# A change to a kernel

A Trainium2 kernel in raw Bass. Each change is traced through the code before it is run; then its result is given, and at the end why.

## The inputs

From the reference program:

~~~python
D_MODEL = 1024
BATCH = 1
SEQ = 512
DEPTH = 2
CHUNK = 64
N_MIXERS = 2
N_CONV_LAYERS = (DEPTH + 1) // 2
N_SSD_LAYERS = DEPTH // 2
N_MOD = 6
EPS = 1e-6
SC_WIDTH = 3
M_EXPAND = 2
M_D_INNER = M_EXPAND * D_MODEL
M_HEAD_DIM = 64
M_N_HEADS = M_D_INNER // M_HEAD_DIM
M_N_GROUPS = 8
M_HEADS_PER_GROUP = M_N_HEADS // M_N_GROUPS
M_D_STATE = 128
M_CONV_WIDTH = 4
M_CONV_DIM = M_D_INNER + 2 * M_N_GROUPS * M_D_STATE
M_IN_DIM = M_D_INNER + M_CONV_DIM + M_N_HEADS
SSD_CHUNK = CHUNK
D_FF = -(-8 * D_MODEL // (3 * 256)) * 256
DEPTH_2 = 1
ATTN_HEAD_DIM = 64
ATTN_WIDTH = D_MODEL // 2
ATTN_HEADS = ATTN_WIDTH // ATTN_HEAD_DIM
LEFT_CHUNKS = 8
BAND = (LEFT_CHUNKS + 1) * CHUNK
REL_CLIP = 128
N_REL = 2 * REL_CLIP + 1
DN_HEAD_DIM = 128
DN_WIDTH = D_MODEL - ATTN_WIDTH
DN_HEADS = DN_WIDTH // DN_HEAD_DIM
CONV_WIDTH = 4
MIX_WIDTH = ATTN_WIDTH + DN_WIDTH
IN_PROJ_WIDTH = 3 * ATTN_WIDTH + 4 * DN_WIDTH + 2 * DN_HEADS
PEER_HEADS = 8
PEER_KEY_DIM = 256
N_KEYS = 128
def setup_inputs(seed=0):
    out = dict(first_inputs(seed))
    for name, value in second_inputs(seed + 1).items():
        if name != "x":
            out[name + "_2"] = value
    return out
def setup_inputs(seed=0):
    import zlib
    import numpy as np
    out = dict(_drawn_inputs(seed))
    spreads = {}
    factors = {'m_conv_b': 5.794,
     'm_d': 3.007,
     'm_norm_g': 21.043,
     'norm1_gain_2': 8.0,
     'attn_q_gain_2': 8.0,
     'attn_k_gain_2': 8.0,
     'attn_out_gain_2': 64.0,
     'dn_a_log_2': 3.987,
     'dn_dt_bias_2': 3.005,
     'dn_out_gain_2': 22.99,
     'norm2_gain_2': 42.302,
     'peer_query_gain_2': 41.256,
     'attn_rel_bias_2': 5.626}
    for name, (base, spread) in spreads.items():
        noise = np.random.default_rng([zlib.crc32(name.encode()), seed]).standard_normal(out[name].shape)
        drawn = base * np.exp(spread * noise) if base else spread * noise
        out[name] = jnp.asarray(drawn.astype(out[name].dtype))
    for name, factor in factors.items():
        out[name] = (out[name] * factor).astype(out[name].dtype)
    return out
~~~

## The kernel

This version passes the check below. Parts that the changes do not touch are left out, as marked.

~~~python
from contextlib import ExitStack
import concourse.bass as bass
from concourse import mybir
ALU = mybir.AluOpType
ACT = mybir.ActivationFunctionType
F32 = mybir.dt.float32
F32R = mybir.dt.float32r
U32 = mybir.dt.uint32
AX_X = mybir.AxisListType.X
D = 1024
S = 512
FF = 2816
KF = 22
EPS = 1e-6
WORDS = 53200
LOW = 15944
# ... lines 17 to 28 left out
CIDENT, CTRI, CTRIS, CBLK, CONES, CGT = 0, 1, 2, 3, 4, 5
# ... lines 30 to 36 left out
    def tick(self, key):
        self.n += 1
        self.value[key] = self.n
        return self.sem, 1
    def at(self, key):
        return self.sem, self.value.get(key, 0)
# ... lines 43 to 48 left out
    def tick(self, key, slot=0):
        self.n[slot] += 16
        self.value[key] = (self.sems[slot], self.n[slot])
        return self.sems[slot], 16
    def at(self, key):
        return self.value.get(key, (self.sems[0], 0))
# ... lines 55 to 60 left out
    def claim(self, key):
        self.no[key] = len(self.keys)
        self.keys.append(key)
        return self.items[self.no[key] % len(self.items)]
# ... lines 65 to 76 left out
    def claim(self, key, banks):
        i = self.turn.get(banks, 0)
        self.turn[banks] = i + 1
        b = banks[i % len(banks)]
        self.where[key] = (b, self.n[b])
        self.n[b] += 1
        return self.aps[b]
    def __getitem__(self, key):
        return self.aps[self.where.get(key, (0, 0))[0]]
    def vacant(self, key):
        b, n = self.where[key]
        return self.sems[b], n
    def release(self, key):
        return self.sems[self.where.get(key, (0, 0))[0]], 1
    def done(self, key):
        b, n = self.where.get(key, (0, -1))
        return self.sems[b], n + 1
class Unissued:
    def then_inc(self, sem, value):
        return self
# ... lines 97 to 99 left out
    def wait_ge(self, sem, value):
        if value > self.known.get(sem.name, 0):
            self.known[sem.name] = value
            if self.e is not None:
                self.e.wait_ge(sem, value)
    def mm(self, o, a, b, start=True, stop=True, skip=False):
        if self.e is None:
            return Unissued()
        return self.e.matmul(o, a, b, start=start, stop=stop, skip_group_check=skip)
# ... lines 109 to 112 left out
    def act(self, o, a, func, bias=0.0, scale=1.0, accum=None):
        if self.e is None:
            return Unissued()
        if accum is None:
            return self.e.activation(o, a, func, bias=bias, scale=scale)
        return self.e.activation(o, a, func, bias=bias, scale=scale, accum_out=accum)
    def tt(self, o, a, b, op):
        if self.e is None:
            return Unissued()
        return self.e.tensor_tensor(o, a, b, op)
# ... lines 123 to 128 left out
    def stt(self, o, a, s, b, op0, op1):
        if self.e is None:
            return Unissued()
        return self.e.scalar_tensor_tensor(out=o, in0=a, scalar=s, in1=b, op0=op0, op1=op1)
# ... lines 133 to 150 left out
    def dma(self, o, a):
        return Unissued() if self.e is None else self.e.dma_start(o, a)
# ... lines 153 to 157 left out
def drive(*programs):
    live = list(programs)
    while live:
        live = [g for g in live if next(g, True) is None]
def build(nc, t, out):
    ctx = ExitStack()
    with ctx:
        book = []
        new_sem = lambda name: ctx.enter_context(nc.semaphore(name))
        signal = lambda name: Signal(new_sem(name), book)
# ... lines 168 to 176 left out
        at = [0]
# ... lines 178 to 186 left out
        def take_r(n, a=None):
            if a is None:
                a = (at[0] + 7) // 8 * 8
                at[0] = a + n
                assert at[0] <= WORDS, at[0]
            views[0] += 1
            v = view(f"rounded{views[0]}", a, n, F32R)
            return v.bitcast(F32), v
# ... lines 195 to 199 left out
        tiles = lambda a, k: a.rearrange("p (k n) -> p k n", k=k)
        xT = tiles(take(4096), 8)
        raw_at = at[0]
        raw = [take(1024) for _ in range(4)]
        tmp = [take(512) for _ in range(8)]
        macc = [take(512) for _ in range(2)]
        rst = [take(512) for _ in range(2)]
        hhf, hhr = [tiles(a, 8) for a in take_r(4096, LOW)]
# ... lines 208 to 213 stand in the diff
            return col[:, a:a + n]
# ... lines 215 to 218 left out
        ones = const[:, CONES, :]
        gt_ = const[:, CGT, :]
        ps = Psum([psum[:, i, :] for i in range(8)], [new_sem(f"bank{i}_free") for i in range(8)], book)
        ga = Psum(tmp[3:6], [new_sem(f"ga{i}_free") for i in range(3)], book)
        sq = Psum(tmp[0:3], [new_sem(f"sq{i}_free") for i in range(3)], book)
# ... lines 224 to 226 left out
        PIECES, pc = [], {}
        def piece(name, src, k=8):
            pc[name] = len(PIECES)
            PIECES.append((src, k))
        def out_pieces(half, src, groups):
            for kk in range(8):
                for k0, nk in groups:
                    piece(("out", half, kk, k0), src[kk, :, k0 * 128:(k0 + nk) * 128], nk)
        FGROUPS, MGROUPS, GROUP = [(0, 8), (8, 8), (16, 6)], [(0, 8), (8, 8)], [(0, 8)]
        for kk in range(8):
# ... lines 237 to 257 stand in the diff
            for n in range(12):
                piece(("dn", f, n), t["win2"][12 + n])
            for m in range(4):
                piece(("dz", f, m), t["win2"][24 + m])
            for kk in range(8):
                piece(("wo", f, kk), t["wout2"][kk])
# ... lines 264 to 269 stand in the diff
            if p >= 2 and due < 144:
# ... lines 271 to 279 left out
        NUMBER = {x: i for i, x in enumerate(LOADS)}
        slot_of = lambda i: i % 8 if i < 16 else i % 4
        former = lambda i: i - 8 if i < 20 else i - 4
        w_in = landed("w_landed", 8)
        w_hi, w_lo, gemm = signal("w_hi"), signal("w_lo"), signal("gemm")
        ada_step, ada_mm, mod_ok = signal("ada_step"), signal("ada_mm"), signal("mod_ok")
        col_in, const_in, x_in = landed("col_landed"), landed("const_landed"), landed("x_landed")
# ... lines 287 to 302 stand in the diff
                src, k = PIECES[n]
                e.dma(raw[s][:, 0:128 * k], src).then_inc(*w_in.tick(LOADS[i], s))
            else:
                j, p = n // 4, n % 4
# ... lines 307 to 321 stand in the diff
                nxt["dve"] += 1
                kind, p = LOADS[a]
# ... lines 324 to 335 stand in the diff
            j, p = n // 4, n % 4
# ... lines 337 to 358 left out
        def dve_fin(e, j):
            o = 4 * j
            bias = cc("adab", o, 4) if j < 24 else cc("adab2", o - 96, 4)
# ... lines 362 to 370 stand in the diff
                    e.wait_ge(*ready(k0 + i))
# ... lines 372 to 377 left out
        def pe_after(e, p, banks):
            for j in FIN.get(p, ()):
                pe_fin(e, j, banks)
        def dve_after(e, p):
            for j in FIN.get(p, ()):
                dve_fin(e, j)
        hrhs = lambda k: (hhr[:, k, :], hlr[:, k, :])
        sq_ok, ln_ok, rs_ok, dve_b, h_hi, h_lo, x_ok, der_ok = [
            signal(n) for n in ("square", "rstd_log", "rstd", "scaled", "h_hi", "h_lo", "x_new", "derived")]
        y_sc = signal("y_scaled")
        shift = lambda i, k: mod[:, 24 * i + k:24 * i + k + 1]
        pre = lambda i, k: der[:, 24 * i + k:24 * i + k + 1]
        post = lambda i, k: der[:, 24 * i + 8 + k:24 * i + 9 + k]
# ... lines 391 to 394 left out
        def x_new(i, k):
            return x_ok.at((i, k))
        def dve_derived(e, i):
            g_pre = cc("ng", 16 * i, 8) if i < 4 else cc("n1" if i == 4 else "n2", 0, 8)
            for j in range(6 * i, 6 * i + 4):
                e.wait_ge(*ps.done(("mod", j)))
            e.wait_ge(*col_in.at(0))
            e.stt(der[:, 24 * i:24 * i + 8], mod[:, 24 * i + 8:24 * i + 16], 1.0, g_pre, ALU.add,
                  ALU.mult).then_inc(*der_ok.tick((i, "pre")))
# ... lines 404 to 420 left out
        def act_rstd(e, name, last, n, r, width=512):
            e.wait_ge(*sq.done(last))
            e.act(r, ps[name][:, 0:width], ACT.Ln, bias=cc("eps"), scale=1.0 / n).then_inc(*ps.release(name))
            e.wait_ge(*ps.done(name))
            e.act(r, r, ACT.Exp, scale=-0.5).then_inc(*rs_ok.tick(name))
        def pe_pre(e, i):
            o = ps.claim(("pre", i), ALL)
            e.wait_ge(*ps.vacant(("pre", i)))
            for k in range(8):
                pe_stat(e, ("pre", i, k), o, ones, k == 0, k == 7)
# ... lines 431 to 474 left out
        def pe_out(e, i, groups, rhs, ready, norm=True, behind_first=None):
# ... lines 476 to 491 left out
        def act_out(e, i, groups, made=0):
# ... lines 493 to 507 left out
        def dve_out(e, i, groups, made=0):
# ... lines 509 to 522 left out
        def pool_out(e, i):
            for kk in range(1, 7):
                key = "post", i, kk
                e.wait_ge(*sq_ok.at(key))
                if kk > 1:
                    e.wait_ge(*sq.done(("post", i, kk - 1)))
                e.tt(ysum, ysum, sq[key], ALU.add).then_inc(*sq.release(key))
        at[0] = BASE
# ... lines 531 to 582 left out
        at[0] = BASE
# ... lines 584 to 621 left out
        arhs = lambda k: (a_r[:, k, :], al_r[:, k, :])
        a_at = lambda half: lambda k: ga.done(("fg", half, k))
        at[0] = BASE
# ... lines 625 to 671 left out
            def done(ins):
                step[0] += 1
                ins.then_inc(*sig.tick((tag, "soft", step[0])))
                e.wait_ge(*sig.at((tag, "soft", step[0])))
# ... lines 676 to 1008 left out
        at[0] = hi_at
# ... lines 1010 to 1022 left out
        half_of = lambda f: slice(256 * f, 256 * f + 256)
        part = [slice(128 * j, 128 * j + 128) for j in range(4)]
        pairs = lambda a: a.rearrange("p (k n) -> p k n", k=2)
        merge = lambda a: a.rearrange("p k n -> p (k n)")
# ... lines 1027 to 1029 left out
        tail = view("tail", LOW, WORDS - LOW, F32)
        t_at = [0]
        def room(n):
            a = t_at[0]
            t_at[0] += n
            assert t_at[0] <= WORDS - LOW, t_at[0]
# ... lines 1036 to 1048 stand in the diff
        vidx = tiles(room(256).bitcast(U32), 16)
# ... lines 1050 to 1063 left out
        NRING = (WORDS - LOW - t_at[0]) // 2048
        ring_mem = [room(2048) for _ in range(NRING)]
        T = tiles(over[:, 4096:6144], 8)
# ... lines 1067 to 1075 stand in the diff
        bg_ = macc[0][:, 0:256]
# ... lines 1077 to 1081 left out
        HB, AVB, ATB, QGB, SCB, QSB = (2, 3, 4, 5, 6, 7), (2,), (3, 4), (4, 5, 6), (2, 3), (7,)
        PJB = ((0, 1, 5, 6, 7), (5, 6, 7))
        rel_in, lvl_in, key_in = landed("rel_landed"), landed("levels_landed"), landed("keys_landed", 2)
        t_h, q_ok, rel_ok, keys_ok = [
            signal(n) for n in ("h_tail", "qk_normed", "rel_masked", "keys_scaled")]
# ... lines 1087 to 1093 left out
        sc_pe, q_rs = signal("key_scores"), signal("query_rstd")
# ... lines 1095 to 1101 stand in the diff
            live = list(programs)
# ... lines 1103 to 1106 left out
        def wait_steps(n):
            for _ in range(n):
                yield
        def some(steps, n):
            for _ in range(n):
                next(steps, None)
        def pe_plain(e, p, o, rhs, ready=None):
# ... lines 1114 to 1119 left out
            ins.then_inc(*gemm.tick(p))
        def pe_pair_stat(e, key, o, mat, start, stop):
            e.wait_ge(*sq_ok.at(key))
            e.mm(o, mat, sq[key][:, 0:256], start, False)
# ... lines 1124 to 1130 stand in the diff
            o = ps.claim(key, HB)
# ... lines 1132 to 1136 left out
        def act_norm(e, i, f):
            for s in range(8):
# ... lines 1139 to 1145 left out
                for k in range(4 * (s - 6), 4 * (s - 6) + 4) if s >= 6 else ():
# ... lines 1147 to 1193 stand in the diff
                    e.wait_ge(*der_ok.at((i, "pre")))
                    e.wait_ge(*x_half(i, f, k))
                    e.wait_ge(*rs_ok.at(("tn", i, f)))
# ... lines 1197 to 1478 left out
        def dve_dnp(e, f):
            for s in range(18):
# ... lines 1481 to 1490 left out
                if 0 <= d < 12:
                    key = "dn", f, d
                    b, y = ga[key], dn_at(d)
                    w = lambda tap: col[:, COL["dcw"] + 12 * tap + d:COL["dcw"] + 12 * tap + d + 1]
# ... lines 1495 to 1502 stand in the diff
                        if f:
                            e.stt(y[:, 0:n], halo[:, d, 3 - n:3], w(tap), y[:, 0:n], ALU.mult, ALU.add).then_inc(
# ... lines 1505 to 1614 left out
        def dve_invert(e, c):
# ... lines 1616 to 1637 left out
            e.wait_ge(*ps.done(("kk", c)))
# ... lines 1639 to 1645 stand in the diff
            e.tt(v4(Db), each(ident), v4(Xb), ALU.subtract).then_inc(*i_dve.tick((c, "D")))
# ... lines 1647 to 1776 left out
        def dve_wo(e, f):
            if f == 0:
                dve_derived_post(e, 4)
            for s in range(9):
                if s:
                    key = "wo", f, s - 1
# ... lines 1783 to 1789 stand in the diff
            for s in range(20):
# ... lines 1791 to 1817 left out
        def act_pq(e, f):
            for s in range(20):
                n = s - 1
                if 0 <= n < 16:
# ... lines 1822 to 1830 left out
                    e.act(b[:, 0:256], ps[key][:, 0:256], ACT.Copy).then_inc(*ps.release(key))
                n = s - 3
                if 0 <= n < 16 and n % 2:
# ... lines 1834 to 1840 stand in the diff
                    q = qrs[:, 16 * f:16 * f + 16]
                    e.act(q, q, ACT.Ln).then_inc(*ln_ok.tick(("qs", f)))
# ... lines 1843 to 1885 left out
        def act_topk(e, c):
            yield from wait_steps(32)
            e.wait_ge(*k_dve.at((c, "gate_in")))
            e.act(gates[c % 2], gates[c % 2], ACT.Exp).then_inc(*k_gate.tick(c))
# ... lines 1890 to 1896 stand in the diff
                for h in (2 * q, 2 * q + 1):
# ... lines 1898 to 1924 left out
            e.tt(g3, g3, sm8[:, 8:16].unsqueeze(2).broadcast_to([128, 8, 16]), ALU.mult).then_inc(*gate_ok.tick(c))
            yield
# ... lines 1927 to 1933 stand in the diff
                e.wait_ge(*k_dve.at((c, "ranked", 4 * q + 3)))
                e.copy(merge(vif[:, 4 * q:4 * q + 4, :]), merge(vidx[:, 4 * q:4 * q + 4, :])).then_inc(*k_dve.tick((c, "vif", q)))
# ... lines 1936 to 1952 left out
            if u:
                e.stt(ea[:, own], ea[:, own], 128.0, taf[:, own], ALU.mult, ALU.add).then_inc(*k_dve.tick((c, "ea", q)))
                e.wait_ge(*k_dve.at((c, "ea", q)))
                if c > 1:
# ... lines 1957 to 1991 stand in the diff
                           both(wait_steps(RANK_AT), first(ranks, 14 if f else 12, 2)))
# ... lines 1993 to 1999 stand in the diff
# ... lines 2000 to 2013 left out
        def both(a, b):
            yield from a
            yield from b
        GROUPS = 128 // GG
# ... lines 2018 to 2026 stand in the diff
                turn_of = [LAST] + turn_of
            slot_no.append(turn_of[0])
            turn_of = turn_of[1:] + turn_of[:1]
# ... lines 2030 to 2032 left out
# ... lines 2033 to 2041 stand in the diff
        stored = landed("stored", 2)
        def pool_gather(e):
# ... lines 2044 to 2049 stand in the diff
                    e.wait_ge(*idx_ok.at((2, 3)))
                if prev[n] is not None:
                    e.wait_ge(*added(prev[n]))
# ... lines 2053 to 2127 left out
        def dve_finish(e, c):
# ... lines 2129 to 2138 left out
            for u in range(2):
# ... lines 2140 to 2142 left out
                e.tt(f, ps["xo", c, u], f, ALU.add).then_inc(*ps.release(("xo", c, u)))
        def store(e, c):
            for u in range(2):
# ... lines 2146 to 2152 stand in the diff
                if i < EARLY:
# ... lines 2154 to 2172 stand in the diff
                if g and grp == 0:
                    pe_finish(e, c - 1)
            pe_add(e, *ALL_GROUPS[-1])
# ... lines 2176 to 2182 stand in the diff
                    ranks = iter(()) if c == 3 else ranked[c + 1]
                    late = act_tok(e, 3) if c == 2 else iter(())
                act_gate(e, c, grp)
# ... lines 2186 to 2197 stand in the diff
                    ranks = iter(()) if c == 3 else ranked[c + 1]
                    late = wait_steps(3) if c == 2 else iter(())
                dve_dots(e, c, grp)
                if g:
# ... lines 2202 to 2209 stand in the diff
        def sp_program(e):
# ... lines 2211 to 2216 left out
        def pe_program(e):
# ... lines 2218 to 2225 left out
            pe_pre(e, 2)
# ... lines 2227 to 2235 stand in the diff
            e.dma(col, t["cols"]).then_inc(*col_in.tick(0))
            e.dma(const.rearrange("p a n -> p (a n)"), t["consts"]).then_inc(*const_in.tick(0))
            e.dma(xT.rearrange("p k n -> p (k n)"), t["xT"]).then_inc(*x_in.tick(0))
# ... lines 2239 to 2248 left out
            act_dt(e)
# ... lines 2250 to 2258 stand in the diff
        def dve_program(e):
# ... lines 2260 to 2275 left out
            dve_pre(e, 2)
# ... lines 2277 to 2286 stand in the diff
        def pool_program(e):
# ... lines 2288 to 2296 stand in the diff
            for x in book:
# ... lines 2298 to 2318 left out
def _layout(inputs):
    import numpy as np
    g = {k: np.asarray(v) for k, v in inputs.items()}
    def slabs(w, width=128):
        k, n = w.shape
        return np.ascontiguousarray(
            w.reshape(k // 128, 128, n // width, width).transpose(2, 1, 0, 3).reshape(n // width, 128, -1))
# ... lines 2326 to 2336 left out
    a["mxbc"] = slabs(np.concatenate([w[:, 4096:5120], w[:, 5120:6144], w[:, 2048:4096]], axis=1))
# ... lines 2338 to 2351 stand in the diff
    ba[:, 0:4] = w[:, 3584:3588]
# ... lines 2353 to 2391 left out
    def stack(ms):
        return np.ascontiguousarray(np.stack(ms, 1).reshape(128, -1).astype(np.float32))
# ... lines 2394 to 2411 left out
~~~

## The check

Each version is built for the chip and then run in the instruction-level simulator with its race detector on. The run must end, and the outputs must be finite and agree with the reference within bounds. A version can fail by a data race, a semaphore race, a deadlock, NaN or inf, wrong values, a read of memory that it has not written, or a refusal by the build. The simulator fills memory that was never written with NaN and refuses most reads of bytes that still belong to an earlier tile.

## Change 1, to the kernel above

~~~diff
--- before.py
+++ after.py
@@ -208,6 +208,11 @@
         hlf, hlr = [tiles(a, 8) for a in take_r(4096, LOW + 4096)]
         yT = tiles(h_mem[:, 0:4096], 8)
         w_f, w_r = take_r(6144, LOW + 8192)
+        h2f, h2r = [tiles(a, 8) for a in take_r(2048, LOW)]
+        l2f, l2r = [tiles(a, 8) for a in take_r(2048, LOW + 2048)]
+        a2f, a2r = [tiles(a, 2) for a in take_r(1024, LOW + 4096)]
+        b2f, b2r = [tiles(a, 2) for a in take_r(1024, LOW + 5120)]
+        w1_f, w1_r = take_r(6144, LOW + 6144)
         raw_first = raw + [h_mem[:, 4096 + 1024 * i:5120 + 1024 * i] for i in range(4)]
         def cc(name, i=0, n=1):
             a = COL[name] + i
@@ -237,21 +242,29 @@
             for part in range(3):
                 piece(("conv", kk, part), t["ain"][8 * part + kk])
         out_pieces(0, t["aout"], GROUP)
-        def ffn_pieces(layer, half):
-            for kk in range(KF):
-                for part in range(2):
-                    piece(("ffn", half, kk, part), t["fin"][layer, 2 * kk + part])
-            out_pieces(half, t["fout"][layer], FGROUPS)
-        ffn_pieces(0, 1)
+        for kk in range(KF):
+            for part in range(2):
+                piece(("ffn", 1, kk, part), t["fin"][0, 2 * kk + part])
+        out_pieces(1, t["fout"], FGROUPS)
         piece("dt", t["mdt"])
         for n in range(32):
             piece(("xbc", n), t["mxbc"][n])
         for kk in range(16):
             piece(("z", kk), t["mz"][kk])
         out_pieces(2, t["mout"], MGROUPS)
-        ffn_pieces(1, 3)
-        NSPLIT = len(PIECES)
+        HALF = []
+        for j in range(KF // 2):
+            HALF += [("gate", 2 * j), ("gate", 2 * j + 1), ("up", 2 * j), ("up", 2 * j + 1)]
+            if j:
+                HALF += [("out", 2 * j - 2), ("out", 2 * j - 1)]
+        HALF += [("out", KF - 2), ("out", KF - 1)]
+        SPLIT = list(range(len(PIECES)))
         for f in range(2):
+            if f:
+                AGAIN = len(SPLIT)
+            for what, kk in HALF:
+                SPLIT.append(len(PIECES))
+                piece(("half", f, what, kk), t["fout2"][kk] if what == "out" else t["fin"][1, 2 * kk + (what == "up")])
             for n in range(12):
                 piece(("qkv", f, n), t["win2"][n])
             piece(("ba", f), t["win2ba"])
@@ -264,6 +277,7 @@
             for kk in range(16):
                 piece(("pq", f, kk), t["pq"][kk])
         NP = len(PIECES)
+        SPLIT_NO = {p: q for q, p in enumerate(SPLIT)}
         LOADS, FIN = [("ada", n) for n in range(16)], {}
         due, credit = 16, 0.0
         for p in range(NP):
@@ -287,16 +301,18 @@
         csil_ok = signal("csil")
         nxt = {}
         def w_tile(p):
-            i = 2048 * (p % 3)
+            q = SPLIT_NO[p]
+            i = 2048 * (q % 3)
             n = 128 * PIECES[p][1]
-            return i, n
+            wf, wr = (w_f, w_r) if q < AGAIN else (w1_f, w1_r)
+            return wf[:, i:i + n], wr[:, i:i + n], wr[:, i + 1024:i + 1024 + n]
         def sp_load(e, i):
             kind, n = LOADS[i]
             s = slot_of(i)
             if former(i) >= 0:
                 old, m = LOADS[former(i)]
                 if old == "w":
-                    e.wait_ge(*(w_lo.at(m) if m < NSPLIT else gemm.at(m)))
+                    e.wait_ge(*(w_lo.at(m) if m in SPLIT_NO else gemm.at(m)))
                 else:
                     e.wait_ge(*ada_step.at(m))
             if kind == "w":
@@ -307,15 +323,19 @@
                 src = t["ada"][j] if j < 24 else t["ada2"][j - 24]
                 e.dma(raw_first[s], src[:, 1024 * p:1024 * p + 1024]).then_inc(*w_in.tick(LOADS[i], s))
         def act_ahead(e):
-            p = nxt["act"]
-            if p >= NSPLIT:
+            q = nxt["act"]
+            if q >= len(SPLIT):
                 return
             nxt["act"] += 1
-            i, n = w_tile(p)
+            p = SPLIT[q]
+            n = 128 * PIECES[p][1]
             e.wait_ge(*w_in.at(("w", p)))
-            if p >= 3:
-                e.wait_ge(*gemm.at(p - 3))
-            e.act(w_r[:, i:i + n], raw[slot_of(NUMBER["w", p])][:, 0:n], ACT.Copy).then_inc(*w_hi.tick(p))
+            if q >= AGAIN + 3 or 3 <= q < AGAIN:
+                e.wait_ge(*gemm.at(SPLIT[q - 3]))
+            if q >= AGAIN:
+                e.wait_ge(*gemm.at(pc["pq", 0, 15]))
+                e.wait_ge(*tk_pe.at((1, 1)))
+            e.act(w_tile(p)[1], raw[slot_of(NUMBER["w", p])][:, 0:n], ACT.Copy).then_inc(*w_hi.tick(p))
         def dve_ahead(e):
             while nxt["dve"] < len(LOADS):
                 a = nxt["dve"]
@@ -324,12 +344,12 @@
                 if kind == "ada":
                     dve_ada(e, p, raw_first[slot_of(a)])
                     continue
-                if p >= NSPLIT:
-                    return
-                i, n = w_tile(p)
+                if p not in SPLIT_NO:
+                    continue
+                n = 128 * PIECES[p][1]
+                high, _, low = w_tile(p)
                 e.wait_ge(*w_hi.at(p))
-                e.tt(w_r[:, i + 1024:i + 1024 + n], raw[slot_of(a)][:, 0:n], w_f[:, i:i + n],
-                     ALU.subtract).then_inc(*w_lo.tick(p))
+                e.tt(low, raw[slot_of(a)][:, 0:n], high, ALU.subtract).then_inc(*w_lo.tick(p))
                 return
         acc_of = lambda j: tmp[4 + j] if j in (2, 3) else macc[j % 2]
         def dve_ada(e, n, src):
@@ -362,9 +382,8 @@
             e.wait_ge(*ada_mm.at(j))
             e.tt(mod[:, o:o + 4], ps["mod", j][:, 0:4], bias, ALU.add).then_inc(*ps.release(("mod", j)))
         def pe_gemm(e, p, o, rhs, k0=0, start=True, stop=True, ready=None, own=None):
-            i, n = w_tile(p)
-            k = n // 128
-            hi, lo = tiles(w_r[:, i:i + n], k), tiles(w_r[:, i + 1024:i + 1024 + n], k)
+            k = PIECES[p][1]
+            _, hi, lo = [tiles(a, k) for a in w_tile(p)]
             e.wait_ge(*w_lo.at(p))
             for i in range(k) if own is None else own:
                 if ready is not None:
@@ -1036,13 +1055,15 @@
             return tail[:, a:a + n]
         H = tiles(room(2048), 8)
         mixd = H[:, 0:4, :]
+        qT = tiles(room(1024), 4)
+        over = room(8704)
+        lvl = tiles(room(896), 7)
+        y2 = tiles(tail[:, 2048:4096], 8)
+        kv_mem = room(4096)
+        kT, vtok = [tiles(kv_mem[:, 2048 * i:2048 * i + 2048], 4) for i in range(2)]
         Sst = room(512)
-        qT = tiles(room(1024), 4)
-        kT, vtok = [tiles(room(2048), 4) for _ in range(2)]
-        over = room(8704)
         htk = [room(1024) for _ in range(2)]
         fin_out = room(1024)
-        lvl = tiles(room(896), 7)
         keys = tiles(room(256), 2)
         iota, qrs = room(16), room(32)
         vals = tiles(room(256), 16)
@@ -1067,9 +1088,8 @@
         Sb = [over[:, 6144 + 512 * i:6656 + 512 * i] for i in range(3)]
         PT = [tiles(over[:, 7680 + 512 * i:8192 + 512 * i], 4) for i in range(2)]
         Q, K, V, Z = [tiles(over[:, 1024 * i:1024 * i + 1024], 4) for i in range(4)]
-        SB = [over[:, 2048:4096], over[:, 0:2048]]
+        SB = [ring_mem[5], ring_mem[6], over[:, 2048:4096], over[:, 0:2048]]
         nine = lambda a: [a[:, 512 * i:512 * i + 512] for i in range(9)]
-        kv_mem = tail[:, 3584:7680]
         spare_set = [kv_mem[:, 512 * i:512 * i + 512] for i in range(8)] + [merge(H[:, 4:6, :])]
         first_set = [m[:, 512 * i:512 * i + 512] for m in ring_mem[0:3] for i in range(4)][0:9]
         SETS = [nine(over[:, 4096:8704]), first_set, nine(over[:, 4096:8704]), spare_set]
@@ -1095,7 +1115,7 @@
         k_dve, k_gate, idx_ok, gate_ok, sc_ok = [
             signal(n) for n in ("ranked", "gate_exp", "experts_found", "gates", "scores_in")]
         tk_pe, f_pe, f_g, f_add = [signal(n) for n in ("turned_h", "turned_x", "gate_row", "out_added")]
-        n1_sq, n1_add, n1_pe = [signal(n) for n in ("half_squares", "half_sum", "half_total")]
+        a_hi, hy_ok = signal("half_gated"), signal("half_out")
         g_dot, g_gelu, g_act, g_diag, g_mm = [
             signal(n) for n in ("dots", "gelu", "gated", "diag", "expert_added")]
         def par(*programs):
@@ -1124,7 +1144,9 @@
             e.mm(o, mat, sq[key][:, 256:512], False, stop).then_inc(*sq.release(key))
         hrows = lambda k: H[:, k, :]
         def x_half(i, f, k):
-            return x_new(3, k) if i == 4 else ps.done(("wo", f, k))
+            if i == 3:
+                return x_new(2, k)
+            return x_ok.at((3, f, k // 2)) if i == 4 else ps.done(("wo", f, k))
         def pe_norm(e, i, f):
             key = "tn", i, f
             yield
@@ -1147,47 +1169,155 @@
                     e.wait_ge(*dve_b.at(("tn", i, f, k)))
                     e.act(hrows(k), hrows(k), ACT.Identity, bias=shift(i, k)).then_inc(*t_h.tick((i, f, k)))
                 yield
-        n1_sum, n1_log = fin_out[:, 0:512], fin_out[:, 512:768]
-        n1_part = [fin_out[:, 512:1024], n1_sum]
-        def act_norm_squares(e):
-            for m in range(4):
-                e.wait_ge(*x_half(4, 1, 2 * m + 1))
-                if m > 1:
-                    e.wait_ge(*n1_add.at(m - 1))
-                e.act(pairs(n1_part[m == 0]), xT[:, 2 * m:2 * m + 2, half_of(1)], ACT.Square).then_inc(*n1_sq.tick(m))
-        def pool_norm_sum(e):
-            for m in range(1, 4):
-                e.wait_ge(*n1_sq.at(m))
-                if m > 1:
-                    e.wait_ge(*n1_add.at(m - 1))
-                e.tt(n1_sum, n1_sum, n1_part[0], ALU.add).then_inc(*n1_add.tick(m))
-        def pe_norm_sum(e):
-            o = ps.claim("n1", HB)
-            e.wait_ge(*ps.vacant("n1"))
-            e.wait_ge(*n1_add.at(3))
-            e.mm(o[:, 0:256], ones, n1_sum[:, 0:256], True, False)
-            e.mm(o[:, 0:256], ones, n1_sum[:, 256:512], False, True).then_inc(*n1_pe.tick(0))
-        def act_norm_root(e):
-            e.wait_ge(*n1_pe.at(0))
-            e.act(n1_log, ps["n1"][:, 0:256], ACT.Ln, bias=cc("eps"), scale=1.0 / D).then_inc(*ps.release("n1"))
-            e.wait_ge(*ps.done("n1"))
-            e.act(n1_log, n1_log, ACT.Exp, scale=-0.5).then_inc(*rs_ok.tick(("tn", 4, 1)))
-        def act_norm_shift(e):
-            for s in range(2):
-                for k in range(4 * s, 4 * s + 4):
-                    e.wait_ge(*dve_b.at(("tn", 4, 1, k)))
-                    e.act(hrows(k), hrows(k), ACT.Identity, bias=shift(4, k)).then_inc(*t_h.tick((4, 1, k)))
-                yield
-        def dve_norm_scale(e):
-            for s in range(2):
-                for k in range(4 * s, 4 * s + 4):
-                    e.wait_ge(*der_ok.at((4, "pre")))
-                    e.wait_ge(*rs_ok.at(("tn", 4, 1)))
-                    e.wait_ge(*tk_pe.at((1, 1)))
-                    e.wait_ge(*gemm.at(pc["pq", 0, 15]))
-                    e.stt(hrows(k), xT[:, k, half_of(1)], pre(4, k), n1_log, ALU.mult, ALU.mult).then_inc(
-                        *dve_b.tick(("tn", 4, 1, k)))
-                yield
+        h_ready = lambda f: lambda k: ga.done(("hb", f, k // 2))
+        gate_of_pair = lambda what, kk: kk // 2 if what == "gate" and kk % 2 else None
+        up_of_pair = lambda what, kk: kk // 2 if what == "up" and kk % 2 else None
+        hb = lambda f, k: ga["hb", f, k // 2][:, half_of(k % 2)]
+        def pe_half_out(e, f, kk):
+            p = pc["half", f, "out", kk]
+            j, u = kk // 2, kk % 2
+            _, hi, lo = [tiles(a, 8) for a in w_tile(p)]
+            e.wait_ge(*w_lo.at(p))
+            e.wait_ge(*ga.done(("hg", f, j)))
+            a, b = a2r[:, j % 2, half_of(u)], b2r[:, j % 2, half_of(u)]
+            for d in range(8):
+                if kk == 0 and d % 2 == 0:
+                    ps.claim(("hy", f, d // 2), (4 + d // 2,))
+                    e.wait_ge(*ps.vacant(("hy", f, d // 2)))
+                o = ps["hy", f, d // 2][:, half_of(d % 2)]
+                e.mm(o, hi[:, d, :], a, kk == 0 and d % 2 == 0, False, True)
+                e.mm(o, hi[:, d, :], b, False, False, True)
+                last = kk == KF - 1 and d % 2 == 1
+                ins = e.mm(o, lo[:, d, :], a, False, last, True)
+                if last and d < 7:
+                    ins.then_inc(*hy_ok.tick((f, d // 2)))
+            ins.then_inc(*gemm.tick(p))
+        def y_done(f, b):
+            return hy_ok.at((f, b)) if b < 3 else gemm.at(pc["half", f, "out", KF - 1])
+        def pe_half(e, f):
+            yield from pe_norm(e, 3, f)
+            for s, (what, kk) in enumerate(HALF):
+                p = pc["half", f, what, kk]
+                if what == "out":
+                    pe_half_out(e, f, kk)
+                else:
+                    key = what, f, kk // 2
+                    if kk % 2 == 0:
+                        ps.claim(key, (2,) if what == "gate" else (3,))
+                        e.wait_ge(*ps.vacant(key))
+                    pe_gemm(e, p, ps[key][:, half_of(kk % 2)], lambda k: (h2r[:, k, :], l2r[:, k, :]),
+                            ready=h_ready(f) if s == 0 else None)
+                pe_after(e, p, (0, 1))
+                yield
+            o = ps.claim(("hs", f), (2,))
+            e.wait_ge(*ps.vacant(("hs", f)))
+            for b in range(4):
+                pe_pair_stat(e, ("hs", f, b), o[:, 0:256], ones, b == 0, b == 3)
+            yield
+            yield
+        def act_half(e, f):
+            for s in range(8):
+                for m in ((0, 1), (2,), (3,))[s] if s < 3 else ():
+                    e.wait_ge(*x_half(3, f, 2 * m + 1))
+                    b = sq.claim(("tn", 3, f, m), (0, 1, 2))
+                    e.wait_ge(*sq.vacant(("tn", 3, f, m)))
+                    e.act(pairs(b), xT[:, 2 * m:2 * m + 2, half_of(f)], ACT.Square).then_inc(*sq_ok.tick(("tn", 3, f, m)))
+                if s == 4:
+                    act_rstd(e, ("tn", 3, f), ("tn", 3, f, 3), D, rst[0][:, 0:256], 256)
+                if s == 5 or f and s in (3, 4):
+                    act_ahead(e)
+                for k in range(4 * (s - 6), 4 * (s - 6) + 4) if s >= 6 else ():
+                    if f:
+                        e.wait_ge(*gemm.at(pc["pq", 0, 15]))
+                        e.wait_ge(*tk_pe.at((1, 1)))
+                    e.wait_ge(*dve_b.at(("tn", 3, f, k)))
+                    e.act(h2r[:, k, :], hb(f, k), ACT.Identity, bias=shift(3, k)).then_inc(*h_hi.tick((3, f, k)))
+                yield
+            for s, (what, kk) in enumerate(HALF):
+                p = pc["half", f, what, kk]
+                if s + 3 < len(HALF):
+                    act_ahead(e)
+                j = gate_of_pair(what, kk)
+                if j is not None:
+                    key = "hg", f, j
+                    g = ga.claim(key, (0, 1, 2))
+                    e.wait_ge(*ga.vacant(key))
+                    e.wait_ge(*gemm.at(p))
+                    e.act(g, ps["gate", f, j], ACT.Silu).then_inc(*ps.release(("gate", f, j)))
+                j = up_of_pair(what, kk)
+                if j is not None:
+                    if j > 1:
+                        e.wait_ge(*gemm.at(pc["half", f, "out", 2 * j - 3]))
+                    e.wait_ge(*ps.done(("up", f, j)))
+                    e.act(a2r[:, j % 2, :], ga["hg", f, j], ACT.Copy).then_inc(*a_hi.tick((f, j)))
+                yield
+            for b in range(4):
+                key = "hs", f, b
+                e.wait_ge(*y_done(f, b))
+                sq.claim(key, (0, 1, 2))
+                e.wait_ge(*sq.vacant(key))
+                e.act(sq[key], ps["hy", f, b], ACT.Square).then_inc(*sq_ok.tick(key))
+            for k in range(8):
+                e.wait_ge(*der_ok.at((3, "post")))
+                ins = e.act(y2[:, k, :], ps["hy", f, k // 2][:, half_of(k % 2)], ACT.Copy, scale=post(3, k))
+                if k % 2:
+                    ins.then_inc(*ps.release(("hy", f, k // 2)))
+                if k == 3:
+                    act_rstd(e, ("hs", f), ("hs", f, 3), D, rst[1][:, 0:256], 256)
+            yield
+            yield
+        def dve_half(e, f):
+            if f == 0:
+                dve_derived(e, 3)
+                dve_derived_post(e, 3)
+            for s in range(8):
+                if s == 5 or f and s in (3, 4):
+                    dve_ahead(e)
+                for k in range(4 * (s - 6), 4 * (s - 6) + 4) if s >= 6 else ():
+                    e.wait_ge(*h_hi.at((3, f, k)))
+                    ins = e.stt(l2r[:, k, :], hb(f, k), shift(3, k), h2f[:, k, :], ALU.add, ALU.subtract)
+                    if k % 2:
+                        ins.then_inc(*ga.release(("hb", f, k // 2)))
+                for k in range(4 * (s - 5), 4 * (s - 5) + 4) if s in (5, 6) else ():
+                    if k % 2 == 0:
+                        ga.claim(("hb", f, k // 2), (0, 1, 2))
+                        e.wait_ge(*ga.vacant(("hb", f, k // 2)))
+                    e.wait_ge(*der_ok.at((3, "pre")))
+                    e.wait_ge(*x_half(3, f, k))
+                    e.wait_ge(*rs_ok.at(("tn", 3, f)))
+                    e.stt(hb(f, k), xT[:, k, half_of(f)], pre(3, k), rst[0][:, 0:256], ALU.mult, ALU.mult).then_inc(
+                        *dve_b.tick(("tn", 3, f, k)))
+                yield
+            made = None
+            for s, (what, kk) in enumerate(HALF):
+                if made is not None:
+                    dve_half_low(e, f, made)
+                if s + 3 < len(HALF):
+                    dve_ahead(e)
+                made = up_of_pair(what, kk)
+                if made is not None:
+                    g = ga["hg", f, made]
+                    e.wait_ge(*ps.done(("gate", f, made)))
+                    e.wait_ge(*gemm.at(pc["half", f, what, kk]))
+                    e.tt(g, ps["up", f, made], g, ALU.mult).then_inc(*ps.release(("up", f, made)))
+                dve_after(e, pc["half", f, what, kk])
+                yield
+            yield
+            e.wait_ge(*rs_ok.at(("hs", f)))
+            for b in range(5):
+                if b < 4:
+                    y = y2[:, 2 * b:2 * b + 2, :]
+                    e.wait_ge(*ps.done(("hy", f, b)))
+                    e.tt(y, y, rst[1][:, 0:256].unsqueeze(1).broadcast_to([128, 2, 256]), ALU.mult).then_inc(
+                        *y_sc.tick((3, f, b)))
+                if b:
+                    x = xT[:, 2 * b - 2:2 * b, half_of(f)]
+                    e.wait_ge(*y_sc.at((3, f, b - 1)))
+                    e.tt(x, x, y2[:, 2 * b - 2:2 * b, :], ALU.add).then_inc(*x_ok.tick((3, f, b - 1)))
+            yield
+        def dve_half_low(e, f, j):
+            e.wait_ge(*a_hi.at((f, j)))
+            e.tt(b2r[:, j % 2, :], ga["hg", f, j], a2f[:, j % 2, :], ALU.subtract).then_inc(*ga.release(("hg", f, j)))
         def dve_norm(e, i, f):
             for s in range(8):
                 for k in range(4 * (s - 5), 4 * (s - 5) + 4) if s in (5, 6) else ():
@@ -1495,8 +1625,6 @@
                     e.wait_ge(*ps.done(key))
                     if f == 0:
                         e.copy(halo[:, d, :], b[:, 253:256]).then_inc(*d_conv.tick((key, "halo")))
-                    else:
-                        e.wait_ge(*idx_ok.at((1, 3)))
                     e.ts(y, b[:, 0:256], w(3), ALU.mult).then_inc(*d_conv.tick((key, 3)))
                     for tap, n in ((2, 1), (1, 2), (0, 3)):
                         e.wait_ge(*d_conv.at((key, tap + 1)))
@@ -1639,7 +1767,7 @@
             e.tt(v4(Lt), v4(Lt), each(tris), ALU.mult).then_inc(*i_dve.tick((c, "L")))
             e.tt(A_, ps["kq", c], dcy, ALU.mult).then_inc(*ps.release(("kq", c)))
             yield
-            e.wait_ge(*lvl_in.at(0))
+            e.wait_ge(*lvl_in.at(f))
             e.wait_ge(*i_pe.at((c, "lt")))
             e.tt(v4(Xb), v4(ps["lt", c]), each(lvl[:, 0, :]), ALU.mult).then_inc(*ps.release(("lt", c)))
             e.wait_ge(*ps.done(("lt", c)))
@@ -1783,7 +1911,7 @@
                     x = xT[:, s - 1, half_of(f)]
                     e.wait_ge(*der_ok.at((4, "post")))
                     e.wait_ge(*gemm.at(pc[key]))
-                    e.wait_ge(*x_new(3, s - 1))
+                    e.wait_ge(*x_half(4, f, s - 1))
                     e.stt(x, ps[key][:, 0:256], post(4, s - 1), x, ALU.mult, ALU.add).then_inc(*ps.release(key))
                 yield
         def pe_pq(e, f):
@@ -1834,7 +1962,7 @@
                     e.wait_ge(*ga.done(("pq", f, n)))
                     key = "sc", f, n // 2
                     for j in range(2):
-                        e.act(SB[j][:, 128 * n - 128:128 * n + 128], ps[key][:, half_of(j)], ACT.Copy).then_inc(
+                        e.act(SB[2 * f + j][:, 128 * n - 128:128 * n + 128], ps[key][:, half_of(j)], ACT.Copy).then_inc(
                             *(ps.release(key) if j else sc_ok.tick((2 * f, n // 2))))
                 if s == 19:
                     e.wait_ge(*ps.done(("qs", f)))
@@ -1890,7 +2018,7 @@
             yield
         def dve_topk(e, c):
             f, j = c // 2, c % 2
-            Sc, cand = tiles(SB[j], 16), tiles(SB[j], 8)
+            Sc, cand = tiles(SB[c], 16), tiles(SB[c], 8)
             va = vals.rearrange("p (h two) n -> p h two n", two=2)
             ia = vif.rearrange("p (h two) n -> p h two n", two=2)
             for q in range(4):
@@ -1927,7 +2055,7 @@
         def dve_found(e, c, q, u, ia):
             own = slice(32 * q, 32 * q + 32)
             pos = merge(tpos)[:, own]
-            scores = SB[c % 2][:, 512 * q:512 * q + 512]
+            scores = SB[c][:, 512 * q:512 * q + 512]
             e3 = scores.rearrange("p (k a) -> p k a", a=16)
             e4 = scores.rearrange("p (h k a) -> p h k a", h=2, k=16)
             if u == 0:
@@ -1957,35 +2085,29 @@
                     e.wait_ge(*g_in.at((c - 2, 127)))
                 e.copy(eidx[c % 2][:, own], ea[:, own]).then_inc(*idx_ok.tick((c, q)))
         def pe_main(e, f):
-            yield from wait_steps(2) if f else pe_norm(e, 4, f)
+            yield from pe_norm(e, 4, f)
             yield from pe_qkv(e, f)
             yield from par(pe_att(e, f), both(wait_steps(16 * f), pe_dnp(e, f)))
             yield from par(pe_invert(e, 2 * f), pe_invert(e, 2 * f + 1), pe_aog(e, f))
             yield from pe_advance(e, 2 * f)
             yield from pe_advance(e, 2 * f + 1)
             yield from pe_post(e, f)
-            if f == 0:
-                pe_norm_sum(e)
             yield from pe_wo(e, f)
             yield from pe_norm(e, 5, f)
             yield from par(pe_pq(e, f), both(pe_tok(e, 2 * f), pe_tok(e, 1) if f == 0 else wait_steps(3)))
         def act_main(e, f, ranks=iter(())):
-            yield from act_norm_shift(e) if f else act_norm(e, 4, f)
+            yield from act_norm(e, 4, f)
             load_rel(e, f)
+            e.dma(merge(lvl), t["levels"]).then_inc(*lvl_in.tick(f))
             if f == 0:
-                e.dma(merge(lvl), t["levels"]).then_inc(*lvl_in.tick(0))
                 e.dma(merge(keys), t["keys"]).then_inc(*key_in.tick("keys", 0))
                 e.dma(iota, t["iota"]).then_inc(*key_in.tick("iota", 1))
             yield from act_qkv(e, f)
             yield from par(act_att(e, f), both(wait_steps(16 * f), act_dnp(e, f)))
             yield from par(act_invert(e, 2 * f), act_invert(e, 2 * f + 1), act_aog(e, f))
-            if f == 0:
-                act_norm_squares(e)
             yield from act_advance(e, 2 * f)
             yield from act_advance(e, 2 * f + 1)
             yield from act_post(e, f)
-            if f == 0:
-                act_norm_root(e)
             yield from wait_steps(9)
             yield from act_norm(e, 5, f)
             yield from par(act_pq(e, f), both(act_tok(e, 2 * f), act_tok(e, 1) if f == 0 else wait_steps(3)),
@@ -1993,7 +2115,7 @@
         def dve_main(e, f, ranks=iter(())):
             if f == 0:
                 dve_derived(e, 4)
-            yield from dve_norm_scale(e) if f else dve_norm(e, 4, f)
+            yield from dve_norm(e, 4, f)
             yield from dve_qkv(e, f)
             yield from par(dve_att(e, f), both(wait_steps(16 * f), dve_dnp(e, f)))
             yield from par(dve_invert(e, 2 * f), dve_invert(e, 2 * f + 1), dve_aog(e, f))
@@ -2018,9 +2140,11 @@
         freed = [over[:, 4096:6144], over[:, 6144:8192], kv_mem[:, 0:2048], kv_mem[:, 2048:4096]]
         SLOTS = ring_mem + freed + [over[:, 2048:4096]]
         LAST = len(SLOTS) - 1
-        FROM, FROM_LAST = 150, 260
-        turn_of, slot_no, last_use, prev = list(range(NRING)), [], {}, []
+        FROM_SEVENTH, FROM, FROM_LAST = 80, 190, 260
+        turn_of, slot_no, last_use, prev = list(range(NRING - 1)), [], {}, []
         for n in range(512):
+            if n == FROM_SEVENTH:
+                turn_of = [NRING - 1] + turn_of
             if n == FROM:
                 turn_of = list(range(NRING, LAST)) + turn_of
             if n == FROM_LAST:
@@ -2033,9 +2157,7 @@
         g_own = signal("expert_added_own")
         def own_add(n):
             s = n % 128
-            if n < 192:
-                return s % 2 == 1 and (16 <= s if n >= 128 else 48 <= s < 124)
-            return 16 <= s < 124 and s % (8 if n < 256 else 16) == 1
+            return 16 <= s < 124 and s % (4 if n < 72 else 2 if n < 192 else 8 if n < 256 else 16) == 1
         by_pe = [n for n in range(512) if not own_add(n)]
         turn = {n: i for i, n in enumerate(by_pe)}
         added = lambda n: g_own.at(n) if own_add(n) else g_mm.at(n)
@@ -2044,6 +2166,10 @@
             for n in range(512):
                 c, i = n // 128, n % 128
                 e.wait_ge(*idx_ok.at((c, i // 32)))
+                if n == NRING - 2:
+                    e.wait_ge(*idx_ok.at((0, 3)))
+                if n == FROM_SEVENTH:
+                    e.wait_ge(*idx_ok.at((1, 3)))
                 if n == FROM:
                     e.wait_ge(*a_pe.at((3, "o")))
                 if n == FROM_LAST:
@@ -2146,7 +2272,7 @@
                 e.wait_ge(*ps.done(("xo", c, u)))
                 e.dma(out[0, 128 * c:128 * c + 128, 512 * u:512 * u + 512], fin_out[:, 512 * u:512 * u + 512]).then_inc(
                     *stored.tick((c, u), u))
-        EARLY, LEFT = 6, 9
+        EARLY, LEFT = 8, 9
         def before_rows(main, ranks):
             for i in range(LEFT):
                 some(ranks, 1)
@@ -2154,19 +2280,19 @@
                     some(main, 1)
         def steps_of(c, grp, main, ranks):
             if c < 2 and next(main, True) is None:
-                some(ranks, 1 + grp % 2 if c == 0 else 0)
-            else:
+                some(ranks, grp % 2 if c == 0 else 0)
+            elif grp % 2:
                 some(ranks, 2 if c == 1 else 1)
         ALL_GROUPS = [(c, grp) for c in range(4) for grp in range(GROUPS)]
         def pe_experts(e):
-            main = pe_main(e, 1)
+            main = both(pe_half(e, 1), pe_main(e, 1))
             before_rows(main, iter(()))
             for g, (c, grp) in enumerate(ALL_GROUPS):
                 if grp == 0:
                     ranks = iter(()) if c == 3 else wait_steps(33)
                     late = pe_tok(e, 3) if c == 2 else iter(())
+                steps_of(c, grp, main, ranks)
                 if grp % 2:
-                    steps_of(c, grp // 2, main, ranks)
                     next(late, None)
                 if g:
                     pe_add(e, *ALL_GROUPS[g - 1])
@@ -2176,7 +2302,7 @@
             pe_finish(e, 3)
         def act_experts(e, ranks):
             ranked = [ranks] + [act_topk(e, c) for c in range(1, 4)]
-            main = act_main(e, 1, ranked[2])
+            main = both(act_half(e, 1), act_main(e, 1, ranked[2]))
             before_rows(main, ranks)
             for g, (c, grp) in enumerate(ALL_GROUPS):
                 if grp == 0:
@@ -2186,12 +2312,12 @@
                 act_diag(e, c, grp)
                 if c and grp == 8:
                     store(e, c - 1)
+                steps_of(c, grp, main, ranks)
                 if grp % 2:
-                    steps_of(c, grp // 2, main, ranks)
                     next(late, None)
         def dve_experts(e, ranks):
             ranked = [ranks] + [dve_topk(e, c) for c in range(1, 4)]
-            main = dve_main(e, 1, ranked[2])
+            main = both(dve_half(e, 1), dve_main(e, 1, ranked[2]))
             before_rows(main, ranks)
             for g, (c, grp) in enumerate(ALL_GROUPS):
                 if grp == 0:
@@ -2202,8 +2328,8 @@
                     dve_add(e, *ALL_GROUPS[g - 1])
                 if c and grp == 1:
                     dve_finish(e, c - 1)
+                steps_of(c, grp, main, ranks)
                 if grp % 2:
-                    steps_of(c, grp // 2, main, ranks)
                     next(late, None)
             dve_add(e, *ALL_GROUPS[-1])
             dve_finish(e, 3)
@@ -2227,9 +2353,7 @@
             pe_xbc(e)
             pe_ssd(e)
             pe_out(e, 2, MGROUPS, orhs, o_lo.at, behind_first=lambda: pe_norm_pair(e, 7, SEVEN))
-            pe_pre(e, 3)
-            pe_ffn(e, 3)
-            pe_out(e, 3, FGROUPS, arhs, a_at(3))
+            drive(pe_half(e, 0))
             drive(pe_main(e, 0))
             pe_experts(e)
         def act_program(e):
@@ -2250,9 +2374,7 @@
             act_xbc(e)
             act_ssd(e)
             act_out(e, 2, MGROUPS, made=1)
-            act_pre(e, 3)
-            act_ffn(e, 3)
-            act_out(e, 3, FGROUPS)
+            drive(act_half(e, 0))
             ranks = act_topk(e, 0)
             drive(act_main(e, 0, ranks))
             act_experts(e, ranks)
@@ -2277,10 +2399,7 @@
             dve_xbc(e)
             dve_ssd(e)
             dve_out(e, 2, MGROUPS, made=1)
-            dve_derived(e, 3)
-            dve_pre(e, 3)
-            dve_ffn(e, 3)
-            dve_out(e, 3, FGROUPS)
+            drive(dve_half(e, 0))
             ranks = dve_topk(e, 0)
             drive(dve_main(e, 0, ranks))
             dve_experts(e, ranks)
@@ -2288,9 +2407,7 @@
             for i in range(2):
                 pool_out(e, i)
             pool_ssd(e)
-            for i in range(2, 4):
-                pool_out(e, i)
-            pool_norm_sum(e)
+            pool_out(e, 2)
             pool_gather(e)
         def begin():
             nxt.update(act=0, dve=0)
@@ -2338,14 +2455,13 @@
     a["mz"] = slabs(w[:, 0:2048])
     a["mout"] = slabs(g["m_w_out"][0])
     fi = []
-    fo = []
     for i in range(2):
         w = g["f_w_in"][i]
         w = np.concatenate([w[:, 0:FF].reshape(D, KF, 128), w[:, FF:2 * FF].reshape(D, KF, 128)], axis=2)
         fi.append(slabs(w.reshape(D, 2 * FF)))
-        fo.append(slabs(g["f_w_out"][i]))
     a["fin"] = np.stack(fi)
-    a["fout"] = np.stack(fo)
+    a["fout"] = slabs(g["f_w_out"][0])
+    a["fout2"] = np.ascontiguousarray(g["f_w_out"][1].reshape(KF, 128, D))
     w = g["w_in_2"][0]
     a["win2"] = slabs(w[:, 0:3584])
     ba = np.zeros((D, 128), np.float32)
~~~

### Trace

1. Hunks in order.
- LOW+0..12288 gets new views: h2, l2, a2, b2, w1.
- Layer 3's FFN pieces become `HALF`, 66 per half, with `SPLIT`, `SPLIT_NO` and `AGAIN` numbering the pieces split into high and low parts.
- `w_tile`, `sp_load`, `act_ahead`, `dve_ahead` and `pe_gemm` use that numbering.
- `tail` is reordered (qT, over, lvl, kv_mem, Sst) and `y2` is added.
- `SB` gets four entries, two of them ring slots 5 and 6.
- Signals `n1_*` become `a_hi`, `hy_ok`. `x_half` has a case for 3, and the `act_norm_squares` family goes.
- `pe_half`, `act_half`, `dve_half` arrive: banks 2, 3, 4..7, pools `sq` and `ga`.
- `lvl` is loaded once per half; a conv wait on `idx_ok (1,3)` goes.
- Gather thresholds, `own_add`, pacing, programs and the host layout (`fout2`) change.

2. Tail space. The same rooms are taken in another order, so `NRING` does not change. H is 0..2048, qT 2048..3072, over 3072..11776, lvl 11776..12672, kv_mem 12672..16768. `y2` is 2048..4096, the bytes of l2. Could `y2` overwrite l2 while it is read? ACT writes bank b's part after reading it under `y_done(f, b)`, a PE count behind the last up piece; TensorE matmuls complete in program order, as the Trainium skill's TensorE page states. Closed there.

3. w1 is tail 6144..12288, which covers part of over and 512 words of lvl. Does half 1 destroy data main 0 still needs? `act_ahead` has `e.wait_ge(*gemm.at(pc["pq", 0, 15]))` and `tk_pe.at((1, 1))` for `q >= AGAIN`. lvl is then reloaded, `lvl_in.tick(f)` against `lvl_in.at(f)`: 16, then 32. The reload follows `act_norm(4,1)`, whose x comes after half 1's last out piece. That use holds.

4. H and the removed waits. `dve_norm_scale` used to wait for `pq` and `tk_pe (1,1)` before writing H. H now shares bytes with h2, and `act_half` carries both waits before `h2r` for f=1. l2 follows `h_hi`; a2 and b2 follow the gate and up products. All are ordered.

5. Scores. `SB[0]`, `SB[1]` are `ring_mem[5]`, `ring_mem[6]`, so NRING is at least 7. With 7, gather n=5 is slot 5 and waits `idx_ok (0,3)`; slot 6 joins at n=80 behind `idx_ok (1,3)`. The conv wait removed for f=1 guarded scores of token block 1 that lived in over; they no longer do. No fault here.

6. PSUM in `pe_half_out`. Bank 4+d//2 takes d even in columns 0:256, d odd in 256:512. Only kk=0, d even has start true; it clears the bank's bits, so d odd overwrites at its first write and then accumulates. kk=10 and kk=21 add. `hy_ok` ticks for b=0..2; b=3 uses `gemm` of the last piece. Legal by the has_written rule. Gate and up pieces set start on both halves of a bank, but the even half is already complete and data is not cleared.

7. Split look-ahead. Half 1: three calls at s=3,4,5 plus 63 under `s + 3 < len(HALF)` make 66. Half 0: one plus 63 is 64, so two must come from `act_out(e, 2, ..., made=1)`, whose body is left out. Likewise `dve_derived_post(e, 3)` now stands at the start of half 0, and where mod 22 and 23 finish is set by left-out lines. Neither can be decided.

8. Pool `ga`. Its slots are three, and `claim` numbers each use when called:
`b = banks[i % len(banks)]; self.where[key] = (b, self.n[b]); self.n[b] += 1`.
`vacant` waits for n releases on that bank's semaphore. So the order of Python calls must be the order of use on the chip. Who calls it? `dve_half`: `ga.claim(("hb", f, k // 2), (0, 1, 2))`. `act_half`: `g = ga.claim(key, (0, 1, 2))` for `("hg", f, j)`. These are two engines' programs sharing one counter.

9. Are the two programs called interleaved? `act_program` and `dve_program` are plain functions; each drives its own generator with `drive(act_half(e, 0))` and `drive(dve_half(e, 0))`, one argument each. A whole program runs before the next. The defaults in `self.where.get(key, (0, 0))` fit a first recording pass in which a key is unknown until another program has run.

10. Run it with ACT recorded before DVE. ACT claims hg for f=0 (11) and f=1 (11) before DVE claims any hb. Bank 0 gets at least seven of those 22. hb (0,0) then gets an n above every hg number of its bank. On the chip DVE's first `e.wait_ge(*ga.vacant(("hb", 0, 0)))` needs releases of hg uses, which `dve_half_low` on DVE itself issues later, after this wait in its own FIFO. The wait cannot end.

11. Other order, DVE before ACT: hb for f=1 is numbered before hg of f=0. hg then waits for hb releases of half 1, which DVE issues only after half 0, which needs hg. That also stalls. A reset of counts before each engine would instead give hb small n, with waits met too early and shared tiles. The driver (after `for x in book:`) is left out, so the only escape is a driver that interleaves the programs; none is visible in plain functions.

12. Does `sq` share this? The printed sq claims (`tn`, `hs`) are in ACT code; half's PSUM claims are in PE code. One claimer each, consistent with the numbering.

13. Remaining places. `steps_of` is now called each group in all three engines with the same condition, so the main generators advance together. `fout2` reshaped to (22,128,1024) gives slices kk with 8 column tiles, as `hi[:, d, :]` expects. `fin[1, 2*kk + part]` matches the gate and up order.

14. Weighing: memory lifetimes, PSUM bits and shapes hold. The `ga` claims from both ACT and DVE break the single order of use that `claim` and `vacant` rely on, and under sequential recording either order stalls. The forecast is a deadlock, softened by the unseen driver and the unseen look-ahead counts.

Verdict before the run: it deadlocks (chance of passing: 42 in 100).

### Result

The version deadlocked.

~~~text
DeadlockException: Deadlock detected!
simulate(): machine quiescent with 48 timeline(s) still parked — deadlock:
  core 0 I-14367: parked on SemWait { wait: SyncWait { sync_type: semaphore, id: 135, ant_name: Some("scaled"), wait_mode: sem_ge_imm, wait_value: Some(25), wait_reg: None }, receive_overhead_ns: 8 }
  core 0 I-21383: parked on SemWait { wait: SyncWait { sync_type: semaphore, id: 110, ant_name: Some("ga2_free"), wait_mode: sem_ge_imm, wait_value: Some(54), wait_reg: None }, receive_overhead_ns: 11 }
  core 0 I-26473: parked on SemWait { wait: SyncWait { sync_type: semaphore, id: 197, ant_name: Some("experts_found"), wait_mode: sem_ge_imm, wait_value: Some(1), wait_reg: None }, receive_overhead_ns: 8 }
  core 0 I-29086: parked on SemWait { wait: SyncWait { sync_type: semaphore, id: 123, ant_name: Some("w_lo"), wait_mode: sem_ge_imm, wait_value: Some(169), wait_reg: None }, receive_overhead_ns: 0 }
[cut]
~~~

## Trying a fix

Step 10 found it: VectorE's wait for `ga2_free` at 54 is its first `hb` claim, numbered behind ScalarE's claims; ScalarE waits for `scaled` at 25, the first `hb` product after 24 earlier ones. `act_half` must claim `hb` before `hg`, with `vacant` readable from another engine's recording.

~~~diff
--- before.py
+++ after.py
@@ -85,5 +85,5 @@
         return self.aps[self.where.get(key, (0, 0))[0]]
     def vacant(self, key):
-        b, n = self.where[key]
+        b, n = self.where.get(key, (0, 0))
         return self.sems[b], n
     def release(self, key):
@@ -1217,4 +1217,6 @@
             yield
         def act_half(e, f):
+            for b in range(4):
+                ga.claim(("hb", f, b), (0, 1, 2))
             for s in range(8):
                 for m in ((0, 1), (2,), (3,))[s] if s < 3 else ():
@@ -1281,5 +1283,4 @@
                 for k in range(4 * (s - 5), 4 * (s - 5) + 4) if s in (5, 6) else ():
                     if k % 2 == 0:
-                        ga.claim(("hb", f, k // 2), (0, 1, 2))
                         e.wait_ge(*ga.vacant(("hb", f, k // 2)))
                     e.wait_ge(*der_ok.at((3, "pre")))
~~~

Each half now numbers four `hb` uses before eleven `hg` uses, in ScalarE's order. The fourth `hb` waits for the first one's release, which `dve_half` issues earlier. The default in `vacant` assumes that `where` survives a first recording pass, as `done` already does. Half 1, hidden until now by the stall, with its gather thresholds and reused memory, is the larger risk; a pass is somewhat more likely than not. Chance of passing: 66 in 100.

The patched version passed the check.

The run confirms that claiming in ScalarE's program cures the stall, and that the gather thresholds and reused memory behind it pass in the simulator; the patched version was not run on a chip. No overlap or part of the change is given up. The `vacant` default was not tested alone. It is needed only if VectorE is recorded before ScalarE, whereas step 10's order finds the key already there. No other printed claim from `ga` needs mending.

## Why change 1 failed

The deciding rule comes from the code: `claim` hands out a slot's use number when the Python call runs, and `vacant` waits for that many releases. On each slot the claims must therefore run in the order of use, and two programs that are recorded one after the other cannot both make them where their uses of a slot alternate. Before the change no printed VectorE line claimed from `ga`. The code settles that a chip would hang as well, because missing releases that the wait needs, those of the `hg` uses, lie behind it on VectorE's in-order queue.

The trace in hindsight. The forecast of a deadlock was right. Steps 8 to 10 decided it: one counter, two claiming programs, and ScalarE numbered before VectorE. Step 10's figure of at least seven uses on bank 0 does not follow from the printed lines, because left-out `ga` claims may lie between the two halves; the unmet wait is on `ga2_free`, and the argument does not need the figure. The unmet wait settles the doubt of steps 11 and 14 about the left-out driver, and it speaks against the per-engine reset imagined in step 11, whose waits would be met too early. The sum behind the awaited release count cannot be recounted, because other `ga` claims are left out. The look-ahead counts of step 7 rest on left-out lines; the patched version leaves them alone and passes, so they did not fail there. The VectorE-first order of step 11 was not run.

To carry over. When a change lets a second engine's program claim from a pool whose `claim` numbers uses at call time, check that, for each slot, the order of those Python calls across the separately recorded programs is the order of use on the chip.
